# A change to a kernel

A Trainium2 kernel in raw Bass. Each change is traced through the code before it is run; then its result is given, and at the end why.

## The inputs

From the reference program:

~~~python
D_MODEL = 1024
BATCH = 1
SEQ = 512
DEPTH = 2
N_EVEN = (DEPTH + 1) // 2
N_ODD = DEPTH // 2
A_HEADS = 8
HEAD_DIM = 64
A_WIDTH = A_HEADS * HEAD_DIM
ATTN_BLOCK = 128
B_WIDTH = D_MODEL // 2
B_BLOCKS = 8
B_BLOCK_DIM = B_WIDTH // B_BLOCKS
CONV_WIDTH = 4
RG_C = 8.0
IN_AB = 3 * A_WIDTH + A_HEADS + 2 * B_WIDTH
C_WIDTH = 2 * D_MODEL
C_GROUPS = 8
C_GROUP_DIM = C_WIDTH // C_GROUPS
C_CHUNK = 128
MEM_LEN = 256
X_HEADS = 4
X_HEAD_DIM = D_MODEL // X_HEADS
N_GROUPS = 4
EXPERTS_PER_GROUP = 8
N_EXPERTS = N_GROUPS * EXPERTS_PER_GROUP
TOP_K = 2
D_EXPERT = D_MODEL // 2
EPS = 1e-6
kernel_name = "hybrid_fox_rglru_gmlp_hmoe"
~~~

The reference program's inputs, by name, type and shape:

~~~text
x: float32 [1, 512, 1024]
mem: float32 [1, 256, 1024]
norm_mix: float32 [2, 1024]
norm_cross: float32 [2, 1024]
norm_mem: float32 [2, 1024]
norm_ffn: float32 [2, 1024]
ab_w_in: float32 [1, 1024, 2568]
ab_f_bias: float32 [1, 8]
ab_q_gain: float32 [1, 64]
ab_k_gain: float32 [1, 64]
ab_conv_w: float32 [1, 4, 512]
ab_conv_b: float32 [1, 512]
ab_wa: float32 [1, 8, 64, 64]
ab_ba: float32 [1, 512]
ab_wx: float32 [1, 8, 64, 64]
ab_bx: float32 [1, 512]
ab_lambda: float32 [1, 512]
ab_w_out: float32 [1, 1024, 1024]
c_w_in: float32 [1, 1024, 4096]
c_b_in: float32 [1, 4096]
c_v_gain: float32 [1, 2048]
c_w_s: float32 [1, 8, 128, 128]
c_b_s: float32 [1, 8, 128]
c_w_out: float32 [1, 2048, 1024]
x_wq: float32 [2, 1024, 1024]
x_wkv: float32 [2, 1024, 2048]
x_wo: float32 [2, 1024, 1024]
x_q_gain: float32 [2, 256]
x_k_gain: float32 [2, 256]
moe_wg: float32 [2, 1024, 4]
moe_bg: float32 [2, 4]
moe_we: float32 [2, 1024, 32]
moe_be: float32 [2, 32]
moe_w_gate: float32 [2, 32, 1024, 512]
moe_w_up: float32 [2, 32, 1024, 512]
moe_w_down: float32 [2, 32, 512, 1024]
~~~

## The kernel

This version passes the check below. Parts that the changes do not touch are left out, as marked.

~~~python
from contextlib import ExitStack
import concourse.bass as bass
from concourse import mybir
F32 = mybir.dt.float32
F32R = mybir.dt.float32r
U32 = mybir.dt.uint32
I32 = mybir.dt.int32
ACT = mybir.ActivationFunctionType
ALU = mybir.AluOpType
AX = mybir.AxisListType
P = 128
D = 1024
KD = D // P
T = 512
TM = T // P
# ... lines 16 to 30 left out
GROUPS, PER_GROUP = 4, 8
EXPERTS = GROUPS * PER_GROUP
# ... lines 33 to 54 left out
ROUTES = GROUPS + EXPERTS
THIN = (KD - 1) * 2 * ROUTES + ROUTES + P
# ... lines 57 to 98 left out
def round_plan():
    names, half = [], {}
    for l in range(LAYERS):
# ... lines 102 to 126 left out
        names += [("route", l, 0), ("logits", l, 0), ("rank", l, 0), ("total", l, 0)]
# ... lines 128 to 159 left out
def program(nc, A, out):
    ctx = ExitStack()
    with ctx:
# ... lines 163 to 194 left out
        before = sb("before", [P, P], F32R)
# ... lines 196 to 201 left out
        fold = sb("fold", [2 * ROUTES, ROUTES])
# ... lines 203 to 212 left out
        xrs = sb("xrs", [P, TM])
# ... lines 214 to 292 left out
        lg = sb("lg", [P, TM, 36], over="extra", skip=20 * E)
# ... lines 294 to 307 left out
        emask = sb("emask", [P, TM, EXPERTS], over="extra", skip=23 * E)
        sel = sb("sel", [P, 2, TM, EXPERTS], over="extra", skip=24 * E)
        cnt = sb("cnt", [P, TM, EXPERTS], F32R, over="extra", skip=26 * E)
        rt1 = sb("rt1", [P, TM, EXPERTS], over="extra", skip=27 * E)
        rt2 = sb("rt2", [P, TM, EXPERTS], over="extra", skip=27 * E + 512)
        tab = sb("tab", [P, EXPERTS, TM, 2], over="extra", skip=9 * E)
        most = sb("most", [P, 1], over="extra", skip=11 * E)
        mosti = sb("mosti", [P, 1], I32, over="extra", skip=11 * E + 64)
        te = sb("te", [P, 2, TM, 2], over="extra", skip=11 * E + 128)
        tew = sb("tew", [P, 2, TM, 4], F32R, over="extra", skip=11 * E + 192)
        xg = sb("xg", [P, 2, KD, 4 * SLOTS], over="extra", skip=12 * E)
        yh = sb("yh", [P, D], F32R, over="acts", skip=0)
        yl = sb("yl", [P, D], F32R, over="acts", skip=4 * E)
        selT = sb("selT", [P, 2, T], F32R, over="acts", skip=8 * E)
        selr = sb("selr", [P, 2, T], over="acts", skip=8 * E)
        rank_src = sb("rank_src", [P, TM, P], over="acts", skip=8 * E)
        weight_src = sb("weight_src", [P, TM, P], over="acts", skip=10 * E)
        scale_src = sb("scale_src", [P, TM, P], over="split_buf", skip=10 * E)
        wtmp = sb("wtmp", [P, T], over="split_buf", skip=10 * E)
        weight_rows = sb("weight_rows", [P, T], over="split_buf", skip=8 * E)
        rank_rows = sb("rank_rows", [P, T], over="extra", skip=30 * E)
        scale_rows = sb("scale_rows", [P, T], over="thin_w")
        oh = sb("oh", [P, 2, TM, 4 * SLOTS], F32R, over="acts", skip=12 * E)
        sg = sb("sg", [P, FE], over="acts", skip=20 * E)
        hh = sb("hh", [P, FE], over="acts", skip=22 * E)
        hT = sb("hT", [P, KF, 2 * SLOTS], over="acts", skip=24 * E)
        tabw = sb("tabw", [P, EXPERTS, TM, 4], F32R, over="extra", skip=28 * E)
        wcol = sb("wcol", [P, 2], over="acts", skip=26 * E)
        iotac = sb("iotac", [P, SLOTS], over="extra", skip=10 * E)
        slot10 = sb("slot10", [P, UNIT], over="extra")
        slot11 = sb("slot11", [P, UNIT], over="acts")
        lgT = sb("lgT", [2 * ROUTES, T], over="extra", skip=12 * E)
        xnl = sb("xnl", [P, TM, D], F32R, over="extra", skip=32 * E)
        xnh = sb("xnh", [P, TM, D], F32R, over="extra", skip=48 * E)
        ps = ctx.enter_context(nc.psum_tensor("ps", [P, 8, 512], F32))
        ring_full = [sem(f"ring_full{i}") for i in range(MOE_RING + 1)]
        wh_ready, wl_ready, w_used = sem("wh_ready"), sem("wl_ready"), sem("w_used")
        acc_done = sem("acc_done")
        taken = [sem("taken0"), sem("taken1")]
        stage_used = sem("stage_used")
        consts_ready = sem("consts_ready")
        params = sem("params_loaded")
        x_loaded = [sem(f"x_loaded{m}") for m in range(TM)]
        squares = sem("squares")
        norm_rstd = sem("norm_rstd")
        var_ready, rstd_ready = sem("var_ready"), sem("rstd_ready")
        hi_ready = sem("hi_ready")
        sq_ready, sq_used = sem("sq_ready"), sem("sq_used")
        heads_ready = sem("heads_ready")
        res_added = sem("res_added")
        out_stored = sem("out_stored")
        S = {n: sem(n) for n in (
            "small_loaded0 small_loaded1 small_loaded2 small_hi small_lo "
            "f_z f_e f_ln negc_ready v_ready xb_ready sp_e sp_ln xc_ready rg_sig rg_l rg_exp rg_var "
            "rg_sqrt rec_ready rec_hi rec_lo gate_ready "
# ... lines 363 to 369 stand in the diff
        over_step = [sem(f"over_step{l}") for l in range(LAYERS)]
        chain, achain, pchain = sem("dve_chain"), sem("act_chain"), sem("pool_chain")
        settled = sem("settled")
        block = ctx.enter_context(nc.Block())
        x_in = A["x"].rearrange("b (m p) d -> p (b m) d", p=P)
        x_out = out.rearrange("b (m p) d -> p (b m) d", p=P)
        mem_in = A["mem"].rearrange("b (m p) d -> p (b m) d", p=P)
        IN_COL = [0, A_W, 3 * A_W + A_HEADS, 2 * A_W, 3 * A_W + A_HEADS + B_W]
        def kcols(w, c0, n):
            return w[:, c0:c0 + n].rearrange("(k p) n -> p k n", p=P)
        def dense_unit(name, l, u):
            if name == "cout":
                c, part = divmod(u, 4)
                return kcols(A["c_w_out"][0], 512 * c, 512)[:, 4 * part:4 * part + 4], 512
            c = u // 2
            w, col = {"in": (A["ab_w_in"][0], IN_COL[c % 5]),
                      "out": (A["ab_w_out"][0], 512 * c),
                      "cin": (A["c_w_in"][0], 512 * ((c + 4) % 8)),
                      "kv": (A["x_wkv"][l], 512 * c),
                      "kv3": (A["x_wkv"][l], 512 * 3),
                      "xq": (A["x_wq"][l], 512 * c),
                      "xo": (A["x_wo"][l], 512 * c)}[name]
            k0 = 4 * ((u + 1) % 2) if name == "out" else 4 * (u % 2)
            return kcols(w, col, 512)[:, k0:k0 + 4], 512
        def row_bcast(v, n):
            return v.rearrange("(a n) -> a n", a=1).to_broadcast([P, n])
        def expert_unit(l, q, j):
            stage, p = divmod(j, 2)
            if stage < 4:
                w = A["moe_w_gate" if stage < 2 else "moe_w_up"]
                src = w[l][bass.ds(q * 2 + p, 1)].rearrange("a (p k) f -> p (a k) f", p=P)
                return src[:, 4 * (stage % 2):4 * (stage % 2) + 4], 512
            src = A["moe_w_down"][l][bass.ds(q * 2 + p, 1)].rearrange("a (p k) f -> p (a k) f", p=P)
            return src[:, 2 * (stage - 4):2 * (stage - 4) + 2], 1024
        def units_before(unit):
            dense = sum(min(max(unit - u, 0), n) for (name, _), (u, n) in PLAN.items() if name != "moe")
            return dense, unit - dense
        def slot(unit, cols):
            s = SLOT[unit]
            mine = ring[:, s, :] if s < RING else (slot6, slot7, slot8, slot9, slot10, slot11)[s - RING][:, :]
            return mine.rearrange("p (k n) -> p k n", n=cols)
        def thin_view(part):
            return thin_w[:, 0:KD * 2 * ROUTES].rearrange("p (k n) -> p k n", n=2 * ROUTES)[:, :, part * ROUTES:(part + 1) * ROUTES]
        def by_row(v):
            return v.rearrange("p (c k) -> p k c", k=KD)
        def half_by_row(v, c):
            return by_row(v)[:, :, 64 * c:64 * (c + 1)]
        def half_row(v, c):
            return v.rearrange("p (k c) -> p k c", k=KD)[:, :, 64 * c:64 * (c + 1)]
        def after(eng, s, n):
            if not isinstance(n, int) or n > 0:
                eng.wait_ge(s, n)
        def nats_upto(kind, l):
            done = NORMS[:NORMS.index((kind, l)) + 1]
            return sum(MM if k == "mem" else TM for k, _ in done)
        def settle(eng):
            eng.sem_inc(settled, 1)
        def first_bank(name):
            return 4 * HALF[name] + (TURN_BANK[name[:2]][name[2]] if name[:2] in TURN_BANK else 0)
        def round_done(eng, name):
            if name[0] in DENSE:
                eng.wait_ge(w_used, first_step(*name) + steps_of(name[0]))
            else:
                eng.wait_ge(acc_done, PLAIN[name] + 1)
            return first_bank(name)
# ... lines 435 to 496 left out
        def _(sp):
            def free_slot(unit, l):
# ... lines 499 to 507 left out
                elif SLOT[unit] == RING + 1:
                    sp.wait_ge(acc_done, PLAIN["nmem", l, MM - 1] + 1)
# ... lines 510 to 516 left out
                elif SLOT[unit] == ONCE:
                    sp.wait_ge(acc_done, PLAIN["route", l, 0] + 1)
# ... lines 519 to 560 left out
        def _(pe):
# ... lines 562 to 596 left out
            def idle_products(bank, n):
                for _ in range(n):
                    pe.matmul(ps[:, bank, :].rearrange("p (a n) -> p a n", n=P), identr[:, :],
                              identr[:, :].unsqueeze(1).to_broadcast([P, TM, P]), start=True, stop=True)
# ... lines 601 to 603 left out
            def norm_T(kind, l, tiles):
                for m in tiles:
                    name = (kind, l, m)
                    after(pe, taken[HALF[name]], NTH[name] - (1 if kind == "ncross" or m else 0))
                    b = first_bank(name)
# ... lines 609 to 622 left out
                    mm.then_inc(acc_done, 1)
# ... lines 624 to 629 left out
            def tile_ready(kind, l, turns):
                def wait(m, k):
                    if (m, k) in turns:
                        norm_T(kind, l, [turns[m, k]])
                    if k == 0:
                        wait_taken(pe, (kind, l, m))
                return wait
            def thin_f(l):
                b = begin(("f", l, 0))
                pe.wait_ge(S["small_lo"], 1)
                for k in range(KD):
                    for i, (part, a) in enumerate(((0, ah), (1, ah), (0, al))):
                        c = (2 * k + part) * ROUTES
                        pe.matmul(ps[:, b, 0:T], thin_w[:, c:c + P], a[:, k, :],
                                  start=(k == 0 and i == 0), stop=(k == KD - 1 and i == 2))
                pe.wait_ge(S["gains_loaded2"], 32)
                pe.transpose(ps[:, b + 2, 0:2 * LAYERS * KD], gstage2[:, :], ident[0:2 * LAYERS * KD, 0:2 * LAYERS * KD])
                norm_row(l, b + 1).then_inc(acc_done, 1)
            def x_turn(l, c, m):
                n = 2 * TM * l
                if c == 0:
                    pe.wait_ge(S["x_half"], TM * l + m + 1)
                else:
                    pe.wait_ge(res_added, TM * (2 * l + 1) + m + 1)
                    pe.wait_ge(S["xt_lo"], n + (TM if m < 3 else TM + 1))
                bank = m if c == 0 else m % 3
                for j in range(4):
                    mm = pe.transpose(ps[:, bank, j * P:(j + 1) * P], x[:, m, (4 * c + j) * P:(4 * c + j + 1) * P], ident[:, :])
                mm.then_inc(S["xt_turned"], 1)
            def first_turns(l):
                begin(("route", l, 0))
                for m in range(TM):
                    x_turn(l, 0, m)
            def routing(l):
                n = 2 * TM * l
                def products(c, low, tiles):
                    pe.wait_ge(S["xt_lo"] if low else S["xt_hi"], n + TM * c + tiles[1])
                    cols = slice(tiles[0] * P, tiles[1] * P)
                    for k in range(4 * c, 4 * c + 4):
                        mm = pe.matmul(ps[:, 3, cols], thin_w[:, 2 * k * ROUTES:2 * k * ROUTES + P], (ah, al)[low][:, k, cols],
                                       start=(k == 0 and not low), stop=(c == 1 and k == KD - 1 and low == 1 and tiles[1] == TM))
                    return mm
                pe.wait_ge(S["small_lo"], l + 2)
                pe.wait_ge(S["xt_lo"], n + TM)
                products(0, 0, (0, 4))
                for m in range(3):
                    x_turn(l, 1, m)
                products(0, 1, (0, 4))
                products(1, 0, (0, 2))
                x_turn(l, 1, 3)
                products(1, 1, (0, 2))
                products(1, 0, (2, 4))
                products(1, 1, (2, 4)).then_inc(acc_done, 1)
                b = begin(("logits", l, 0))
                for m in range(TM):
                    if m < TM - 1:
# ... lines 686 to 693 stand in the diff
                flat = cnt[:, :, :].rearrange("p m e -> p (m e)")
                mm = pe.matmul(ps[:, b, 0:TM * EXPERTS], before[:, :], flat, start=True, stop=False)
                for m in range(1, TM):
                    mm = pe.matmul(ps[:, b, m * EXPERTS:TM * EXPERTS], ones[:, :], flat[:, 0:(TM - m) * EXPERTS],
                                   start=False, stop=(m == TM - 1))
                mm.then_inc(acc_done, 1)
                b = begin(("total", l, 0))
# ... lines 701 to 707 stand in the diff
                    pe.wait_ge(S["negc_ready"], 1)
                    for j in range(TM):
                        mm = pe.transpose(ps[:, b, j * A_HEADS:(j + 1) * A_HEADS], negc[:, j * P:(j + 1) * P],
                                          ident[0:A_HEADS, 0:A_HEADS])
                    mm.then_inc(acc_done, 1)
                def heads_turn(name, src, n):
                    b = begin((name, l, 0))
                    pe.wait_ge(heads_ready, n)
                    for g in range(A_PAIRS):
                        for m in range(TM):
                            mm = pe.transpose(ps[:, b + g, m * P:(m + 1) * P], src[:, m, g * P:(g + 1) * P], ident[:, :])
                    mm.then_inc(acc_done, 1)
                def row_of(h):
                    return identr[:, h:h + 1].to_broadcast([P, P])
                def tops(r):
                    def run():
                        b = begin(("top", l, r))
                        if r == 0:
                            wait_taken(pe, ("kT", l, 0))
                            pe.wait_ge(S["c_rows"], 1)
                        g, tiles = TOPS[r]
                        for t, i in enumerate(tiles):
                            for e in range(2):
                                d = slice(e * A_DIM, (e + 1) * A_DIM)
                                pe.matmul(ps[:, b + 2 * t + e, 0:(i + 1) * P], qTr[d, g, i * P:(i + 1) * P],
                                          kTr[d, g, 0:(i + 1) * P], start=True, stop=False)
                        for t, i in enumerate(tiles):
                            for e in range(2):
                                n = (i + 1) * P
                                pe.matmul(ps[:, b + 2 * t + e, 0:n], row_of(2 * g + e), negcr[:, 0:n], start=False, stop=False)
                                mm = pe.matmul(ps[:, b + 2 * t + e, i * P:n], identr[:, :], causal[:, :],
                                               start=False, stop=True)
                        mm.then_inc(acc_done, 1)
                    return run
                def m_turn():
                    b = begin(("mT", l, 0))
                    wait_taken(pe, ("top", l, 3))
                    for i in range(TM):
                        mm = pe.transpose(ps[0:A_HEADS, b, i * P:(i + 1) * P], nmax[:, i * A_HEADS:(i + 1) * A_HEADS],
                                          ident[:, :])
                    mm.then_inc(acc_done, 1)
                def scores(u):
                    g, j = FOX_UNITS[u]
                    n = T - j * P
                    if u >= 2:
                        pe.wait_ge(S["fe_done"], 2 * (u - 1))
                    for e in range(2):
                        d = slice(e * A_DIM, (e + 1) * A_DIM)
                        pe.matmul(ps[:, fox_scores(u) + e, 0:n], kT[d, g, j * P:(j + 1) * P], qT[d, g, j * P:T],
                                  start=True, stop=False)
                    for e in range(2):
                        pe.matmul(ps[:, fox_scores(u) + e, 0:n], row_of(2 * g + e), negm[:, j * P:T], start=False, stop=False)
                        mm = pe.matmul(ps[:, fox_scores(u) + e, 0:P], causal[:, :], identr[:, :], start=False, stop=True)
                    mm.then_inc(S["fs_done"], 1)
                def values(u):
# ... lines 763 to 784 left out
                for g in range(2):
# ... lines 786 to 788 left out
                    mm.then_inc(acc_done, 1)
# ... lines 790 to 794 left out
                idle_products(fox_out(1), 6)
# ... lines 796 to 803 left out
            def gmlp(l):
                pe.wait_ge(S["y_added"], TM * PAIRS * l)
                def row():
                    b = begin(("rrow", l, 0))
                    norm_row(l, b).then_inc(acc_done, 1)
# ... lines 809 to 833 left out
                idle_products(4 * HALF["cin", l, 7], 6)
                dense("cout", l, 0, gh, gl, ready=lambda k: pe.wait_ge(S["gt_lo"], k + 1), between=between)
                dense("cout", l, 1, gh, gl, between={6: lambda: norm_T("nmem", l, range(MM))})
            def cross(l):
# ... lines 838 to 842 left out
                def k_turn(r):
                    def run():
# ... lines 845 to 850 left out
                        mm.then_inc(acc_done, 1)
# ... lines 852 to 975 left out
            def experts(l):
# ... lines 977 to 987 left out
                def do_gather(b, block, bank):
                    if block == 0:
                        pe.wait_ge(S["oh_ready"], b0 + b + 1)
                    if bank == GATHER:
                        after(pe, S["xg_ready"], 4 * (b0 + b) + block)
                        if b == 1 and block == 0:
                            pe.wait_ge(S["rows_ready"], 3 * (l + 1))
                    gather(b, bank, block).then_inc(S["x_gathered"], 1)
                def first_gathers():
                    pe.wait_ge(S["xn_hi"], 2 * TM * (l + 1))
                    def add_half(a, low, m, block):
                        bank = FIRST_BANKS[block]
                        for kk in range(2):
                            k = 2 * block + kk
                            mm = pe.matmul(ps[:, bank, kk * 256:(kk + 1) * 256], a[:, m, k * P:(k + 1) * P],
                                           oh[:, 0, m, :], start=(m == 0 and not low and kk == 0),
                                           stop=(m == TM - 1 and low and kk == 1))
                        return mm
                    for m in range(TM):
                        if m < TM - 1:
                            pe.wait_ge(S["oh_tile"], (TM - 1) * l + m + 1)
                        else:
                            pe.wait_ge(S["oh_ready"], b0 + 1)
                        for block in range(4):
                            add_half(xnh, False, m, block)
                    pe.wait_ge(S["xn_low"], 2 * (l + 1))
                    for blocks in ((0, 1), (2, 3)):
                        for m in range(TM):
                            pe.wait_ge(S["xn_lo"], 6 * l + 3 + m)
                            for block in blocks:
                                mm = add_half(xnl, True, m, block)
                                if m == TM - 1:
                                    mm.then_inc(S["x_gathered"], 1)
                def turn_rows():
                    pe.wait_ge(S["rows_src"], l + 1)
                    for bank, src in ((ROW_BANKS[0], rank_src), (ROW_BANKS[1], weight_src), (ROW_BANKS[2], scale_src)):
                        for m in range(TM):
                            mm = pe.transpose(ps[:, bank, m * P:(m + 1) * P], src[:, m, :], ident[:, :])
                        mm.then_inc(S["rows_turned"], 1)
                def do_mix(q, m, bank):
                    if m == 0:
                        if q == 0 and l + 1 < LAYERS:
                            pe.wait_ge(S["wsT_ready"], 1)
                        pe.wait_ge(S["selT_ready"], q0 + q + 1)
                        after(pe, S["y_added"], 4 * (q0 + q))
                        for half in range(2):
                            pe.wait_ge(S["y_split"], 2 * (q0 + q) + half + 1)
                            mm = mix_half(q, 0, bank, half)
                    else:
                        if m >= 2 and bank != GATE:
                            pe.wait_ge(S["y_added"], 4 * (q0 + q) + 4 - m)
                        mm = mix(q, m, bank)
                    mm.then_inc(S["mixed"], 1)
                def do_hidden(q, bank, part):
                    if bank == GATE:
                        pe.wait_ge(S["xg_ready"], 4 * (b0 + q // 2) + 2 * part + 2)
                        if part == 0:
# ... lines 1045 to 1051 stand in the diff
                    if part == 0:
                        pe.wait_ge(S["hT_ready"], q0 + q + 1)
                        after(pe, S["y_added"], 4 * (q0 + q) - 1)
                    down(part, loaded(q, 4 + part)).then_inc(stage_used, 1)
                def last_down(q):
                    pe.wait_ge(S["hT_ready"], q0 + q + 1)
                    after(pe, S["y_added"], 4 * (q0 + q) - 1)
                    down(0, loaded(q, 4)).then_inc(stage_used, 1)
                    w = loaded(q, 5)
                    down_half(0, w).then_inc(S["half_down"], 1)
                    down_half(1, w).then_inc(stage_used, 1)
                def last_mix(q):
                    pe.wait_ge(S["selT_ready"], q0 + q + 1)
                    pe.wait_ge(S["y_added"], 4 * (q0 + q))
                    for half in range(2):
                        pe.wait_ge(S["y_split"], 2 * (q0 + q) + half + 1)
                        for m in range(TM):
                            for i, a in enumerate((yh, yl)):
                                mm = pe.matmul(ps[:, LAST_MIX[half][m], :], selT[:, q % 2, m * P:(m + 1) * P],
                                               a[:, 512 * half:512 * (half + 1)], start=(i == 0), stop=(i == 1))
                            mm.then_inc(S["mixed" if half else "half_mixed"], 1)
                def pair(q):
                    b = q // 2
                    more = b + 1 < BATCHES
                    if more or q == 2 * b:
                        do_hidden(q, GATE, 0)
                    if q == 0:
                        all_taken(pe, ("nmix", l + 1, 0))
                        turn_rows()
                    do_hidden(q, GATE, 1)
                    do_hidden(q, UP, 0)
                    if q == 0 and l + 1 < LAYERS:
                        pe.wait_ge(S["selT_ready"], q0 + 1)
                        pe.wait_ge(S["ws_masked"], 1)
                        pe.wait_ge(S["xg_ready"], 4 * b0 + 4)
                        for g in range(C_GROUPS):
                            mm = pe.transpose(ps[:, MIX + g // 4, (g % 4) * P:(g % 4 + 1) * P], wsn[:, g, :], ident[:, :])
                        mm.then_inc(S["ws_turned"], 1)
                    do_hidden(q, UP, 1)
                    if more:
                        do_gather(b + 1, 2 * (q % 2), GATHER)
                    if q:
                        do_mix(q - 1, 2, Y)
                    pe.wait_ge(S["h_ready"], q0 + q + 1)
                    after(pe, S["hT_ready"], q0 + q)
                    hidden_T().then_inc(S["hT_done"], 1)
                    if q:
                        do_mix(q - 1, 3, MIX)
                    if q + 1 == PAIRS:
                        last_down(q)
                        last_mix(q)
                        return
                    do_down(q, 0)
                    do_down(q, 1)
                    if more:
                        do_gather(b + 1, 2 * (q % 2) + 1, GATHER)
# ... lines 1108 to 1174 left out
        def _(act):
# ... lines 1176 to 1202 left out
            def tile_hi(name, dst, m, kts, k0=0):
                b = round_done(act, name)
# ... lines 1205 to 1217 left out
            def head_squares(name, tiles, dim):
                b = round_done(act, name)
# ... lines 1220 to 1224 left out
            def copy_out(name, dst, tiles, kind):
                b = round_done(act, name)
# ... lines 1227 to 1232 left out
            def fox(l, square):
# ... lines 1234 to 1247 left out
                def c_keys():
                    b = round_done(act, ("cT", l, 0))
                    act.activation(ckey[:, :], ps[:, b, 0:TM * A_HEADS], ACT.Copy).then_inc(took(("cT", l, 0)), 1)
                def q_round():
                    b = round_done(act, ("qT", l, 0))
                    for g in range(A_PAIRS):
                        act.activation(qTr[:, g, :], ps[:, b + g, :], ACT.Copy, scale=qg[:, :])
                def q_out():
                    b = round_done(act, ("qT", l, 0))
# ... lines 1257 to 1261 left out
                def k_copy():
                    b = round_done(act, ("kT", l, 0))
# ... lines 1264 to 1274 left out
                b = round_done(act, ("mT", l, 0))
# ... lines 1276 to 1281 left out
                for g, (dst, bias) in enumerate(((xbT, bab), (iT, bxb))):
                    b = round_done(act, ("rg", l, g))
# ... lines 1284 to 1362 left out
            def cross(l):
# ... lines 1364 to 1421 left out
                def square(c, m):
                    after(act, S["half_squares"], n + TM * c + m)
                    act.activation(half_junk[:, :], x[:, m, 512 * c:512 * (c + 1)], ACT.Square, scale=float(D) ** -0.5,
                                   accum_out=xms[:, c, m:m + 1]).then_inc(S["half_squares"], 1)
                def high(c, m):
                    act.wait_ge(S["xt_turned"], n + TM * c + m + 1)
                    bank = m if c == 0 else m % 3
                    act.activation(ah[:, 4 * c:4 * c + 4, m * P:(m + 1) * P],
                                   ps[:, bank, :].rearrange("p (k n) -> p k n", n=P), ACT.Copy).then_inc(S["xt_hi"], 1)
                for m in range(TM):
                    act.wait_ge(S["x_half"], TM * l + m + 1)
# ... lines 1433 to 1446 left out
            def xn_high(c, m):
                act.activation(half_row(xnh[:, m, :], c), half_by_row(x[:, m, :], c), ACT.Copy).then_inc(S["xn_hi"], 1)
            def small_hi(l):
                act.wait_ge(S["small_scaled"], l + 1)
# ... lines 1451 to 1459 left out
            def experts(l):
# ... lines 1461 to 1467 left out
                def gathered(b, block, bank):
                    act.wait_ge(S["x_gathered"], 4 * (b0 + b) + block + 1)
# ... lines 1470 to 1474 left out
                    ins.then_inc(S["xg_ready"], 1)
                def pair(q):
# ... lines 1477 to 1479 left out
                    act.wait_ge(S["wcol_ready"], q0 + q + 1)
                    after(act, S["h_ready"], q0 + q)
                    silu().then_inc(S["silu_done"], 1)
# ... lines 1483 to 1553 left out
        def _(dve):
# ... lines 1555 to 1579 left out
            def tile_lo(name, hi, lo, m, kts):
                his[0] += 1
                dve.wait_ge(hi_ready, his[0])
                b = first_bank(name)
# ... lines 1584 to 1610 left out
            def residual(name, cols, last, tiles=range(TM)):
                b = round_done(dve, name)
# ... lines 1613 to 1622 left out
            def fox(l):
# ... lines 1624 to 1631 left out
                dve.tensor_tensor(fold[:, :], ident[0:2 * ROUTES, 0:ROUTES], ident[0:2 * ROUTES, ROUTES:2 * ROUTES], ALU.add)
# ... lines 1633 to 1637 left out
                def f_inputs():
                    b = round_done(dve, ("f", l, 0))
# ... lines 1640 to 1657 left out
                def k_out():
                    b = round_done(dve, ("kT", l, 0))
# ... lines 1660 to 1663 left out
                def xb_out():
                    b = round_done(dve, ("in", l, 2))
# ... lines 1666 to 1669 left out
                def maxima(r):
                    g, tiles = TOPS[r]
                    b = round_done(dve, ("top", l, r))
# ... lines 1673 to 1704 left out
                b = round_done(dve, ("in", l, 4))
# ... lines 1706 to 1775 left out
            def gmlp(l):
                def v_part(c, m):
                    def run():
# ... lines 1779 to 1781 left out
                        b = round_done(dve, ("cin", l, c))
# ... lines 1783 to 1793 left out
                b = round_done(dve, ("rrow", l, 0))
# ... lines 1795 to 1807 left out
                def u_scale(c, m):
                    def run():
                        b = round_done(dve, ("cin", l, c))
# ... lines 1811 to 1853 left out
            def cross(l):
# ... lines 1855 to 1865 left out
                def k_out(r):
                    def run():
                        b = round_done(dve, ("xkT", l, r))
# ... lines 1869 to 1889 left out
                                      ALU.mult).then_inc(S["pn_done"], 1)
                def output_lo(h, part):
                    dve.wait_ge(S["o_hi"], 2 * (h0 + h) + part + 1)
                    dve.tensor_tensor(al[:, 2 * h + part, :], ps[:, O_BANK + part, :],
                                      ah[:, 2 * h + part, :].bitcast(F32), ALU.subtract).then_inc(S["o_copied"], 1)
                def last_lo():
                    for part in range(2):
                        output_lo(X_HEADS - 1, part)
                for n in range(SCORES):
                    maxima(n)
                for n in range(N_ITEMS):
                    normalise(n)
                    if n + SCORES < N_ITEMS:
                        maxima(n + SCORES)
                    if n % TM >= 2 and n > TM:
                        output_lo(n // TM - 1, n % TM - 2)
                split(("xo", l), 0, {4: last_lo})
                def small_scale():
                    dve.wait_ge(S[f"small_loaded{l + 1}"], 32)
                    dve.tensor_tensor(wsmall[:, :, :], wsmall[:, :, :],
                                      gcol[:, l, :].unsqueeze(2).to_broadcast([P, KD, ROUTES]), ALU.mult)\
                       .then_inc(S["small_scaled"], 1)
                def half_added():
                    b = round_done(dve, ("xo", l, 0))
                    for m in range(TM):
                        dve.tensor_tensor(x[:, m, 0:512], ps[:, b + m, :], x[:, m, 0:512], ALU.add).then_inc(S["x_half"], 1)
                    dve.engine_nop().then_inc(took(("xo", l, 0)), 1)
                def low(c, m):
                    dve.wait_ge(S["xt_hi"], 2 * TM * l + TM * c + m + 1)
                    bank = m if c == 0 else m % 3
                    dve.tensor_tensor(al[:, 4 * c:4 * c + 4, m * P:(m + 1) * P],
                                      ps[:, bank, :].rearrange("p (k n) -> p k n", n=P),
                                      ah[:, 4 * c:4 * c + 4, m * P:(m + 1) * P].bitcast(F32), ALU.subtract)\
                       .then_inc(S["xt_lo"], 1)
                split(("xo", l), 1, {2: small_scale, 3: half_added, 6: lambda: small_lo(l)})
                for m in range(TM):
                    low(0, m)
                for m in range(2):
                    xn_lo(l, 0, m)
                b = round_done(dve, ("xo", l, 1))
                def rest_added(m):
                    dve.tensor_tensor(x[:, m, 512:1024], ps[:, b + m, :], x[:, m, 512:1024], ALU.add).then_inc(res_added, 1)
                for m in range(TM):
                    rest_added(m)
                dve.engine_nop().then_inc(took(("xo", l, 1)), 1)
                for m in range(TM):
                    low(1, m)
                b = round_done(dve, ("route", l, 0)) + 3
                for m in range(TM):
                    ins = dve.tensor_copy(lgT[:, m * P:(m + 1) * P], ps[0:2 * ROUTES, b, m * P:(m + 1) * P])
                    ins.then_inc(S["lg_copied"] if m < TM - 1 else took(("route", l, 0)), 1)
            def tb(j):
                return tab[:, :, :, j].rearrange("p e m -> p m e")
            def small_lo(l):
                dve.wait_ge(S["small_hi"], l + 2)
                dve.tensor_tensor(thin_view(1), wsmall[:, :, :], thin_view(0).bitcast(F32), ALU.subtract)\
# ... lines 1946 to 1955 stand in the diff
                four = [P, TM, GROUPS]
                link(dve.tensor_reduce(gmax[:, :], lg[:, :, 0:GROUPS], AX.X, ALU.max))
                link(dve.tensor_tensor(gbest[:, :, :], lg[:, :, 0:GROUPS], gmax[:, :].unsqueeze(2).to_broadcast(four),
                                       ALU.is_equal))
                link(dve.scalar_tensor_tensor(out=gcode[:, :, :], in0=gbest[:, :, :], scalar=float(2 * GROUPS),
                                              in1=ids[:, 0:GROUPS].unsqueeze(1).to_broadcast(four),
                                              op0=ALU.mult, op1=ALU.subtract))
                link(dve.tensor_reduce(gtop[:, :], gcode[:, :, :], AX.X, ALU.max))
                link(dve.tensor_tensor(goff[:, :, :], gtop[:, :].unsqueeze(2).to_broadcast(four), gcode[:, :, :], ALU.subtract))
                link(dve.scalar_tensor_tensor(out=emask[:, :, :].rearrange("p m (g j) -> p m g j", g=GROUPS),
                                              in0=goff[:, :, :].unsqueeze(3).to_broadcast([P, TM, GROUPS, PER_GROUP]),
                                              scalar=-2.5e37, in1=lg[:, :, GROUPS:ROUTES].rearrange("p m (g j) -> p m g j", g=GROUPS),
                                              op0=ALU.mult, op1=ALU.add))
                for m in range(TM):
                    ins = dve.max(em8[:, m, :], emask[:, m, :])
                link(ins)
                for m in range(TM):
                    ins = dve.max_index(ei8[:, m, :], em8[:, m, :], emask[:, m, :])
                link(ins)
                link(dve.tensor_copy(eid[:, :, :], ei8[:, :, 0:2]))
                both = [P, 2, TM, EXPERTS]
                link(dve.tensor_tensor(sel[:, :, :, :], ids[:, :].unsqueeze(1).unsqueeze(1).to_broadcast(both),
                                       eid[:, :, :].rearrange("p m j -> p j m").unsqueeze(3).to_broadcast(both), ALU.is_equal))
                dve.tensor_tensor(cnt[:, :, :], sel[:, 0, :, :], sel[:, 1, :, :], ALU.add).then_inc(S["cnt_ready"], 1)
                dve.tensor_tensor(ge[:, :, :], lg[:, :, 0:GROUPS], gmax[:, :].unsqueeze(2).to_broadcast(four),
                                  ALU.subtract).then_inc(S["g_sub"], 1)
                dve.tensor_tensor(ed[:, :, :], em8[:, :, 1:2], em8[:, :, 0:1], ALU.subtract).then_inc(S["e_sub"], 1)
                b = round_done(dve, ("rank", l, 0))
                dve.scalar_tensor_tensor(out=tb(0), in0=ps[:, b, 0:TM * EXPERTS].rearrange("p (m e) -> p m e", e=EXPERTS),
                                         scalar=1.0, in1=cnt[:, :, :].bitcast(F32), op0=ALU.add, op1=ALU.mult)\
                   .then_inc(took(("rank", l, 0)), 1)
                wait_taken(dve, ("rank", l, 0))
            def token_weights(l):
                dve.wait_ge(S["g_exp"], l + 1)
                link(dve.tensor_reduce(gw[:, :, 0], gee[:, :, :], AX.X, ALU.add))
                link(dve.reciprocal(gw[:, :, :], gw[:, :, :]))
                dve.wait_ge(S["e_exp"], l + 1)
                link(dve.tensor_scalar(w01[:, :, 0:1], ex[:, :, :], 1.0, None, ALU.add))
                link(dve.reciprocal(w01[:, :, 0:1], w01[:, :, 0:1]))
                link(dve.tensor_tensor(gw[:, :, :], gw[:, :, :], xrs[:, :].unsqueeze(2), ALU.mult))
                link(dve.tensor_tensor(w01[:, :, 0:1], w01[:, :, 0:1], gw[:, :, :], ALU.mult))
                link(dve.tensor_tensor(w01[:, :, 1:2], w01[:, :, 0:1], ex[:, :, :], ALU.mult))
            def slot_table(l):
                full = [P, TM, EXPERTS]
                link(dve.tensor_tensor(rt1[:, :, :], sel[:, 0, :, :], w01[:, :, 0:1].to_broadcast(full), ALU.mult))
                link(dve.tensor_tensor(rt2[:, :, :], sel[:, 1, :, :], w01[:, :, 1:2].to_broadcast(full), ALU.mult))
                link(dve.tensor_tensor(tb(1), rt1[:, :, :], rt2[:, :, :], ALU.add))
            def split_table():
                each = xrs[:, :].unsqueeze(1).to_broadcast([P, EXPERTS, TM])
                dve.tensor_copy(tabw[:, :, :, 0], tab[:, :, :, 1])
                dve.tensor_copy(tabw[:, :, :, 2], each)
                dve.drain()
                dve.tensor_tensor(tabw[:, :, :, 1], tab[:, :, :, 1], tabw[:, :, :, 0].bitcast(F32), ALU.subtract)
                dve.tensor_tensor(tabw[:, :, :, 3], each, tabw[:, :, :, 2].bitcast(F32), ALU.subtract)
                dve.drain()
            def row_sources():
# ... lines 2012 to 2016 left out
                dve.tensor_copy(scale_src[:, :, :], xrs[:, :].unsqueeze(2).to_broadcast([P, TM, P])).then_inc(S["rows_src"], 1)
            def rows_out(l):
                for i, rows in enumerate((rank_rows, weight_rows, scale_rows)):
                    dve.wait_ge(S["rows_turned"], 3 * l + i + 1)
                    ins = dve.tensor_copy(rows[:, :], ps[:, ROW_BANKS[i], :])
                    ins.then_inc(S["rows_ready"], 1)
                dve.wait_ge(S["rows_ready"], 3 * (l + 1))
            def most_slots(l):
                b = round_done(dve, ("total", l, 0))
# ... lines 2026 to 2049 left out
            def xn_lo(l, c, m):
                dve.wait_ge(S["xn_hi"], 2 * TM * l + TM * c + m + 1)
                dve.tensor_tensor(half_row(xnl[:, m, :], c), half_by_row(x[:, m, :], c), half_row(xnh[:, m, :], c).bitcast(F32),
                                  ALU.subtract).then_inc(S["xn_lo"], 1)
            def experts(l):
                q0, b0 = PAIRS * l, BATCHES * l
                def columns(b):
                    after(dve, S["x_gathered"], 4 * (b0 + b - 1))
                    if b == 0:
                        for m in range(TM):
# ... lines 2060 to 2062 left out
                            ins.then_inc(S["oh_tile"] if m < TM - 1 else S["oh_ready"], 1)
                        return
                    four = [P, TM, 4, SLOTS]
                    dve.tensor_tensor(oh[:, b % 2, :, :].rearrange("p m (e s) -> p m e s", s=SLOTS),
                                      iota[:, :].unsqueeze(1).unsqueeze(1).to_broadcast(four),
                                      tab[:, 4 * b:4 * b + 4, :, 0:1].rearrange("p e m o -> p m e o").to_broadcast(four),
                                      ALU.is_equal).then_inc(S["oh_ready"], 1)
                def slot_rows(q):
# ... lines 2071 to 2077 left out
                    dve.scalar_tensor_tensor(out=wtmp[:, :], in0=rows, scalar=number, in1=scale_rows[:, :], op0=ALU.is_equal,
                                             op1=ALU.mult, accum_out=wcol[:, 1:2]).then_inc(S["wcol_ready"], 1)
                    dve.wait_ge(S["wcol_ready"], q0 + q + 1)
                    dve.tensor_scalar(selT[:, q % 2, :], rows, number, None, ALU.is_equal).then_inc(S["selT_ready"], 1)
# ... lines 2082 to 2084 left out
                def hide(q):
                    dve.wait_ge(stage_used, STAGES * (q0 + q) + 4)
                    dve.wait_ge(S["silu_done"], q0 + q + 1)
                    dve.wait_ge(S["wcol_ready"], q0 + q + 1)
# ... lines 2089 to 2123 left out
                for m in range(TM):
                    xn_lo(l, 1, m)
# ... lines 2126 to 2174 left out
        def _(pool):
# ... lines 2176 to 2187 left out
            def xn_low(l, c, m):
                pool.wait_ge(S["xn_hi"], 2 * TM * l + TM * c + m + 1)
                pool.tensor_tensor(half_row(xnl[:, m, :], c), half_by_row(x[:, m, :], c), half_row(xnh[:, m, :], c).bitcast(F32),
                                   ALU.subtract).then_inc(S["xn_low"], 1)
# ... lines 2192 to 2235 left out
            for l in range(LAYERS):
# ... lines 2237 to 2239 left out
                if l % 2 == 0:
# ... lines 2241 to 2244 left out
                    round_done(pool, ("qT", l, 0))
                    pool.memset(negcr[:, :].bitcast(F32), 0.0).then_inc(S["rows_clear"], 1)
                    round_done(pool, ("kT", l, 0))
# ... lines 2248 to 2250 left out
                else:
                    round_done(pool, ("nmix", l, TM - 1))
# ... lines 2253 to 2274 left out
                pool.wait_ge(S["half_squares"], 2 * TM * l + TM)
                link(pool.tensor_scalar(xms[:, 0, :], xms[:, 0, :], EPS, None, ALU.add))
                for m in range(2, TM):
                    xn_low(l, 0, m)
                for m in range(TM):
                    pool.wait_ge(S["half_squares"], 2 * TM * l + TM + m + 1)
                    link(pool.tensor_tensor(xrs[:, m:m + 1], xms[:, 0, m:m + 1], xms[:, 1, m:m + 1], ALU.add))
                    pool.tensor_tensor(xrs[:, m:m + 1], xrs[:, m:m + 1], halfp[:, 0:1], ALU.pow).then_inc(S["x_rstd"], 1)
                if l + 1 < LAYERS:
# ... lines 2284 to 2286 left out
                    pool.wait_ge(S["wcol_ready"], 1)
# ... lines 2288 to 2329 left out
~~~

## The check

Each version is built for the chip and then run in the instruction-level simulator with its race detector on. The run must end, and the outputs must be finite and agree with the reference within bounds. A version can fail by a data race, a semaphore race, a deadlock, NaN or inf, wrong values, a read of memory that it has not written, or a refusal by the build. The simulator fills memory that was never written with NaN and refuses most reads of bytes that still belong to an earlier tile.

## Change 1, to the kernel above

~~~diff
--- before.py
+++ after.py
@@ -363,7 +363,7 @@
             "rows_clear c_rows fs_done fe_done fo_done fo_copied fo_ready fo_hi fo_lo q_turned q_out s_done mx_done p_done pn_done pt_done pt_copied o_done o_hi o_copied "
             "gains_loaded gains_loaded2 gains_turned gains_ready f_scaled k_rounded k_copied gb_scaled u_scaled u_out blocks_loaded mem_loaded spatial_done v_pre v_out vbias_loaded bs_loaded v_scaled ws_loaded ws_masked ws_turned wsT_ready gt_ready gt_hi gt_lo "
             "g_sub g_exp e_sub e_exp cnt_ready tab_ready "
-            "small_scaled x_half xt_turned xt_hi xt_lo half_squares x_rstd xn_hi xn_lo xn_low lg_copied oh_tile oh_ready x_gathered xg_ready rows_src rows_turned rows_ready selT_ready wcol_ready silu_done "
+            "small_scaled x_half xt_turned xt_hi xt_lo half_squares x_rstd xn_hi xn_lo xn_low lg_copied oh_tile oh_ready x_gathered xg_ready rows_src rows_turned rows_ready selT_ready wcol_ready silu_done logit_tile "
             "h_ready hT_done hT_ready yh_ready y_split mixed y_added half_down half_mixed half_out"
         ).split()}
         over_full = [sem(f"over_full{l}") for l in range(LAYERS)]
@@ -686,8 +686,8 @@
                         pe.wait_ge(S["lg_copied"], (TM - 1) * l + m + 1)
                     else:
                         wait_taken(pe, ("route", l, 0))
-                    mm = pe.matmul(ps[:, b, m * P:m * P + ROUTES], lgT[:, m * P:(m + 1) * P], fold[:, :], start=True, stop=True)
-                mm.then_inc(acc_done, 1)
+                    mm = pe.matmul(ps[:, b + m, 0:ROUTES], lgT[:, m * P:(m + 1) * P], fold[:, :], start=True, stop=True)
+                    mm.then_inc(S["logit_tile"] if m < TM - 1 else acc_done, 1)
                 b = begin(("rank", l, 0))
                 idle_products(b + 2, 19)
                 pe.wait_ge(S["cnt_ready"], l + 1)
@@ -701,7 +701,7 @@
                 for m in range(TM):
                     mm = pe.matmul(ps[:, b, 0:EXPERTS], ones[:, :], cnt[:, m, :], start=(m == 0), stop=(m == TM - 1))
                 mm.then_inc(acc_done, 1)
-                idle_products(first_bank(("rank", l, 0)) + 2, 5)
+                idle_products(first_bank(("rank", l, 0)) + 2, 3)
             def fox(l):
                 def c_turn():
                     b = begin(("cT", l, 0))
@@ -1045,7 +1045,6 @@
                             after(pe, S["silu_done"], q0 + q)
                     elif part == 0:
                         after(pe, S["h_ready"], q0 + q)
-                        pe.wait_ge(S["wcol_ready"], q0 + q + 1)
                     w = loaded(q, 2 * bank + part)
                     hidden_in(bank, q // 2, q % 2, part, w).then_inc(stage_used, 1)
                 def do_down(q, part):
@@ -1946,10 +1945,14 @@
                    .then_inc(S["small_lo"], 1)
             def route(l):
                 dve.tensor_copy(iotac[:, :], iota[:, :])
-                b = round_done(dve, ("logits", l, 0))
                 for m in range(TM):
+                    if m < TM - 1:
+                        b = first_bank(("logits", l, 0))
+                        dve.wait_ge(S["logit_tile"], (TM - 1) * l + m + 1)
+                    else:
+                        b = round_done(dve, ("logits", l, 0))
                     dve.wait_ge(S["x_rstd"], TM * l + m + 1)
-                    ins = dve.scalar_tensor_tensor(out=lg[:, m, :], in0=ps[:, b, m * P:m * P + ROUTES], scalar=xrs[:, m:m + 1],
+                    ins = dve.scalar_tensor_tensor(out=lg[:, m, :], in0=ps[:, b + m, 0:ROUTES], scalar=xrs[:, m:m + 1],
                                                    in1=rbias[:, l, :], op0=ALU.mult, op1=ALU.add)
                 ins.then_inc(took(("logits", l, 0)), 1)
                 wait_taken(dve, ("logits", l, 0))
~~~

### Trace

1. The hunks in order.
 - Hunk 1 adds the name `logit_tile` to the semaphore table `S`.
 - Hunk 2 (PE, `routing`) moves logits tile m from bank `b`, columns `m*P..`, to bank `b + m`, columns 0:36. Each matmul now increments: `logit_tile` for m = 0..2, `acc_done` for m = 3.
 - Hunk 3 cuts the second `idle_products` from 5 to 3.
 - Hunk 4 (PE, `do_hidden`) drops `pe.wait_ge(S["wcol_ready"], q0 + q + 1)` before UP, part 0.
 - Hunk 5 (DVE, `route`) waits per tile and reads `ps[:, b + m, 0:ROUTES]` into `lg[:, m, :]`.

2. `logit_tile` is spelled alike in the table, on PE and on DVE. It is one more semaphore; the full count cannot be formed from the printed lines, and one name is small growth. It has one incrementing engine, PE, on matmuls that complete in program order.

3. Counts. With l = 0, PE increments for m = 0, 1, 2 give 1, 2, 3, and DVE waits for `3*0 + m + 1` = 1, 2, 3. With l = 1 the values are 4, 5, 6 on both sides. A middle trip, l = 1 and m = 1: PE has raised the count to 5 and DVE waits for 5. The last tile uses `round_done`, which waits `acc_done >= PLAIN[name] + 1`. `acc_done` previously had one increment for the round and still has exactly one, from m = 3, so later `PLAIN` numbers keep their meaning.

4. Is `b` right in both DVE branches? `first_bank(("logits", l, 0))` is what `round_done` returns for a name outside `DENSE`, so both give the same bank. PE takes `b` from `begin`, whose body is left out but whose result already had to match `round_done` in the passing code.

5. Which banks are b..b+3? `routing` writes its sums to literal bank 3 and DVE reads `round_done(...("route", l, 0)) + 3`, so route is in half 0. Before logits tile 0, PE waits only for `lg_copied`, with `wait_taken(pe, ("route", l, 0))` left to the last tile. That makes sense only if logits is in the other half, so b = 4 unless `TURN_BANK`, which serves turn rounds, offsets it; the tiles then go to banks 4, 5, 6, 7. No index passes bank 7.

6. Could banks 5 to 7 still be read by an earlier round? `("xo", l, 1)` leaves four tiles in `b + m`, read by `rest_added(0..3)`. PE's `x_turn(l, 1, 3)` waits `res_added >= TM*(2l+1) + 4`, which counts all four adds of that half. That turn precedes logits on the PE queue, so all four banks are drained before tile 0, even without relying on `begin`.

7. Does DVE reading tile m collide with PE writing tile m+1? At m = 0 DVE reads bank 4 while PE may write bank 5; at m = 2 it reads bank 6 against bank 7. The Trainium skill's PSUM page makes a collision a matter of same bank and quadrant. In the old layout all four were in one bank, so an early read there would have collided; the move by bank removes this. The earlier lgT copies read bank 3, also separate.

8. Accumulation: each matmul is `start=True, stop=True` in its own bank, so no open group loses its bits. The output is [128, 36], lhsT is 72 by 128 and `fold` 72 by 36, as before. DVE reads fp32 PSUM with one tensor input there; `rbias` is in SBUF.

9. Does the earlier write of `lg` hit bytes PE still reads? `lgT` starts at `extra` 12E with 2048 bytes per partition, while `lg` starts at 20E. With E at 1024 bytes (8E between slot-sized buffers suggests this), `lgT` ends at 14E. Tile 3's matmul can run beside the `lg[:, 0, :]` write without shared bytes. Other engines' older reads there are no less ordered: between tile 0 and tile 3 PE waits only on DVE events.

10. After the loop, `ins.then_inc(took(("logits", l, 0)), 1)` sits on the last read and DVE is strict FIFO, so the earlier three reads are behind it. `wait_taken(dve, ...)` still precedes the first use of `lg`. The rank products wait `cnt_ready`, produced later on DVE. The 19 idle products before that wait go to bank `first_bank(rank) + 2`: is this a logits bank being read? If rank is in half 0 the bank is 2, separate; in half 1 `begin` would have to wait for the logits round to be taken. The body of `begin` is left out, but the route, logits, rank, total order alternates halves, which gives bank 2.

11. Deadlock in the interleaving? DVE tile m waits `x_rstd`, which Pool derives from `half_squares`, and those come from x, already added by DVE. PE tile m+1 waits `lg_copied`, which DVE issued before `route`. No cycle forms.

12. Hunk 3 leaves three idle products in the same bank. `idle_products` signals nothing, and its results are read by no printed line. Fewer take away no signal and no wait.

13. Hunk 4: what did the removed wait protect? PE does not read `wcol`; its readers printed are ACT before `silu` and DVE's `hide`, which keep their own waits on `wcol_ready`. For q >= 1, UP's former content is read by `hide(q-1)`, and `after(pe, S["h_ready"], q0 + q)` stays.

14. For q = 0, could UP be one of `ROW_BANKS`, with DVE's `rows_out` still reading it? The wait would then have ordered PE behind those copies, since `wcol_ready` follows them. The constants are left out. A printed guard for rows stands elsewhere: the GATHER bank waits `rows_ready >= 3*(l+1)`. That is a hint rather than a proof, so it stays the open risk.

15. The first gathers: if UP is among `FIRST_BANKS`, `do_hidden(q, GATE, 1)` has already waited `xg_ready >= 4*b0 + 4` before UP. This covers q = 0.

16. Does anyone learn of `wcol` through UP's `stage_used`? DVE writes it itself, and ACT waits on it by name. `wtmp` lies over `scale_src`, read by PE in `turn_rows`, and DVE waits `rows_turned` before. No printed reader loses its order.

17. Weighing: the riskiest new access is DVE's read of bank 4+m beside PE's write of bank 5+m, closed by separate banks and by `dve.wait_ge(S["logit_tile"], (TM - 1) * l + m + 1)`. The remaining doubt is the dropped `wcol_ready` wait at q = 0, which would show as a PSUM data race if UP were a row bank. The forecast is a pass.

Verdict before the run: it passes the check (chance of passing: 77 in 100).

### Result

The version passed the check. It also gave the right result on a Trainium2 chip.

## Why change 1 passed

A near version failed with a data race:

~~~text
PsumBankConflict: PSUM bank conflict (core 0): DVE READ(ps) and the earlier PE WRITE(ps) both use PSUM bank 4, partitions 0-31, and nothing orders them: the earlier instruction is PE instruction #1875 and engine DVE is only synchronized with PE instructions through #1873.
Prior Instruction I-3529 :  PE Matmult wait:S[lg_copied]>=3 out=[dt.float32@ps_set+2304:[[4096, 128], [1, 36]]] in=[dt.float32@fold_70_set:[[36, 72], [1, 36]], dt.float32@lgT_192_set+256:[[512, 72], [1, 128]]] start_tensor_calc=True stop_tensor_calc=True tile_size=(128, 128) tile_position=(0, 0)  update:S[logit_tile]++1
[cut]
~~~

From that version to this one:

~~~diff
--- before.py
+++ after.py
@@ -687,5 +687,5 @@
                     else:
                         wait_taken(pe, ("route", l, 0))
-                    mm = pe.matmul(ps[:, b, m * P:m * P + ROUTES], lgT[:, m * P:(m + 1) * P], fold[:, :], start=True, stop=True)
+                    mm = pe.matmul(ps[:, b + m, 0:ROUTES], lgT[:, m * P:(m + 1) * P], fold[:, :], start=True, stop=True)
                     mm.then_inc(S["logit_tile"] if m < TM - 1 else acc_done, 1)
                 b = begin(("rank", l, 0))
@@ -1953,5 +1953,5 @@
                         b = round_done(dve, ("logits", l, 0))
                     dve.wait_ge(S["x_rstd"], TM * l + m + 1)
-                    ins = dve.scalar_tensor_tensor(out=lg[:, m, :], in0=ps[:, b, m * P:m * P + ROUTES], scalar=xrs[:, m:m + 1],
+                    ins = dve.scalar_tensor_tensor(out=lg[:, m, :], in0=ps[:, b + m, 0:ROUTES], scalar=xrs[:, m:m + 1],
                                                    in1=rbias[:, l, :], op0=ALU.mult, op1=ALU.add)
                 ins.then_inc(took(("logits", l, 0)), 1)
~~~

The weak place is the early read. With a `logit_tile` increment per tile, DVE scales one tile while PE may already be writing later ones. `dve.wait_ge(S["logit_tile"], (TM - 1) * l + m + 1)` orders tile m's read behind PE's writes up to tile m's, and behind no later tile's.

The rest is carried by `ps[:, b + m, 0:ROUTES]` on both engines: each tile has its own bank, so PE's later tiles use banks DVE is not yet reading.

The near version kept `ps[:, b, m * P:m * P + ROUTES]`. Its message names a DVE read and PE instruction #1875, with DVE synchronized only through #1873. The write sits at offset 2304 = 4·512 + 256, so it is bank 4, column 256: tile m = 2, agreeing with its `lg_copied` wait for 3. The message does not print which read met it; it is likely tile 0's. Different columns did not help.

The rule comes from the message and from the Trainium skill's PSUM page: unordered accesses by two engines to one bank and quadrant collide, whatever the columns. Before the change all four tiles also shared one bank, but one `acc_done` increment after the last matmul, met by `round_done`, kept every read behind every write.

The trace in hindsight. The forecast was right, for the real cause: step 7 decided it, seeing that the old one-bank layout would collide under per-tile reads.

Step 5: "PE waits only for `lg_copied`" is unsupported, since `begin(("logits", l, 0))` comes first and its body is left out. Its guess b = 4 is confirmed by the message's bank 4.

Step 13: "its readers printed are ACT before `silu` and DVE's `hide`" is false. The printed lines there are waits on `wcol_ready`, not reads; Pool has such a wait too, `pool.wait_ge(S["wcol_ready"], 1)`.

Steps 10 and 14 rested on left-out lines: the rank round's half, and which banks are `ROW_BANKS` and `UP`. The pass shows no race detected from dropping PE's `wcol_ready` wait, without proving step 14's bank layout.

To carry over. When one completion signal for several PSUM tiles is split into one per tile, check that tiles still being written lie in other banks (or quadrants) than the tile being read; disjoint columns of one bank are not enough.
